# A change to a kernel

A Trainium2 kernel in raw Bass. Each change is traced through the code before it is run; then its result is given, and at the end why.

## The inputs

From the reference program:

~~~python
D_MODEL = 1024
BATCH = 1
SEQ = 256
DEPTH = 4
CHUNK = 64
N_MIXERS = 3
N_A = (DEPTH + 2) // 3
N_B = (DEPTH + 1) // 3
N_C = DEPTH // 3
D_FF = 2816
EPS = 1e-6
NEG_INF = -1e30
HEADS_A = 16
HEAD_DIM_A = D_MODEL // HEADS_A
LEFT_CHUNKS = 8
BAND = (LEFT_CHUNKS + 1) * CHUNK
REL_CLIP = 128
GMLP_CHUNK = 128
D_GATE = D_MODEL
GMLP_GROUPS = 8
GMLP_GROUP_DIM = D_GATE // GMLP_GROUPS
HEADS_C = 8
HEAD_DIM_C = D_MODEL // (2 * HEADS_C)
Q_BLOCK = 128
DEPTH_2 = 2
MEM_LEN = 256
NEG_INF_2 = -1e30
FORCE_SCORE = 1e4
CONV_CH = 512
CONV_WIDTH = 31
NSA_HEADS = 8
NSA_KV_GROUPS = 2
NSA_HEAD_DIM = 64
CMP_BLOCK = 32
CMP_STRIDE = 16
CMP_HIDDEN = 256
SLC_BLOCK = 64
N_SELECT = 16
WINDOW = 512
NSA_QBLOCK = 64
MLA_HEADS = 4
Q_RANK = 384
KV_RANK = 256
QK_NOPE = 128
QK_ROPE = 64
V_DIM = 128
ROPE_THETA = 10000.0
ATTN_QBLOCK = 128
REL_BUCKETS = 32
REL_MAX_DIST = 128
XATTN_HEADS = 4
XATTN_HEAD_DIM = 128
FFN_HIDDEN = -(-8 * D_MODEL // (3 * 256)) * 256
_drawn_inputs = setup_inputs
def setup_inputs(seed=0):
    out = dict(first_inputs(seed))
    for name, value in second_inputs(seed + 1).items():
        if name != "x":
            out[name + "_2"] = value
    return out
def setup_inputs(seed=0):
    import zlib
    import numpy as np
    out = dict(_drawn_inputs(seed))
    spreads = {}
    factors = {'b_ln_g': 3.661,
     'b_ln_b': 3.528,
     'rel_bias_2': 8.0,
     'norm_mix_2': 8.0,
     'norm_xattn_2': 8.0,
     'norm_mem_2': 8.0,
     'norm_ffn_2': 6.562,
     'norm_final_2': 2.704,
     'conv_b_2': 7.538,
     'conv_ln_g_2': 8.0,
     'conv_ln_b_2': 8.0,
     'cmp_pos_k_2': 8.0,
     'cmp_w1_k_2': 4.474,
     'cmp_b1_k_2': 8.0,
     'cmp_w2_k_2': 4.443,
     'cmp_b1_v_2': 8.0,
     'mla_norm_q_2': 8.0,
     'mla_norm_kv_2': 8.0}
    for name, (base, spread) in spreads.items():
        noise = np.random.default_rng([zlib.crc32(name.encode()), seed]).standard_normal(out[name].shape)
        drawn = base * np.exp(spread * noise) if base else spread * noise
        out[name] = jnp.asarray(drawn.astype(out[name].dtype))
    for name, factor in factors.items():
        out[name] = (out[name] * factor).astype(out[name].dtype)
    return out
~~~

## The kernel

This version passes the check below. Parts that the changes do not touch are left out, as marked.

~~~python
import math
from contextlib import ExitStack
import concourse.bass as bass
from concourse import mybir
F32 = mybir.dt.float32
F32R = mybir.dt.float32r
I32 = mybir.dt.int32
ALU = mybir.AluOpType
ACT = mybir.ActivationFunctionType
AX = mybir.AxisListType
P = 128
S = 256
NT = S // P
D = 1024
KD = D // P
DEPTH = 4
DEPTH2 = 2
D_FF = 2816
KF = D_FF // P
GROUPS_F = 1 + (D_FF - 256) // 512
# ... lines 21 to 25 left out
DH = 64
# ... lines 27 to 34 left out
CMP_STRIDE = 16
# ... lines 36 to 40 left out
NOPE = 128
ROPE = 64
# ... lines 43 to 51 left out
RING = 9
LOADS = 6
SLOT = 2048
# ... lines 55 to 57 left out
    def __init__(self, sem, reached, step=1):
        self.sem, self.reached, self.step, self.count = sem, reached, step, 0
    def next(self, key):
        self.count += self.step
        self.reached[key] = self.count
        return self.step
    def also(self, key):
        self.reached[key] = self.count
    def at(self, key):
        return self.reached.get(key, 1)
    def has(self, key):
        return key in self.reached
# ... lines 70 to 72 left out
    def take(self, pe, key):
        i = self.which[self.n % len(self.which)]
        self.n += 1
        if i in self.owner:
            for reader in self.readers:
                if reader.has(self.owner[i]):
                    pe.wait_ge(reader.sem, reader.at(self.owner[i]))
        self.owner[i] = key
        self.taken[key] = i
        return self.tiles[i]
    def of(self, key):
        return self.tiles[self.taken.get(key, 0)]
# ... lines 85 to 87 left out
        while bank in [self.which[(self.n + k) % len(self.which)] for k in range(n)]:
            self.n += 1
class Split:
    def __init__(self, high, low):
        self.high, self.low = high, low
    def __getitem__(self, i):
        return Split(self.high[i], self.low[i])
# ... lines 95 to 101 left out
def weight_chunks(w):
    out = []
    def cols(key, m, c0, n, each=256):
# ... lines 105 to 119 left out
        at = 0
# ... lines 121 to 130 left out
    for i in range(DEPTH):
        ffn(("ff1", i), w["ff1_w_in"][i], w["ff1_w_out"][i])
        kind, j = i % 3, i // 3
# ... lines 134 to 142 left out
    for l in range(DEPTH2):
# ... lines 144 to 156 left out
        for c in range(6):
            halves((*L, "merge", c), w_in, (COL_MERGE + c * 512, 512))
            if c in (1, 2):
                gate = [out.pop() for _ in range(2)][::-1]
# ... lines 161 to 181 left out
def build(nc, w, out, plan, stop=None):
# ... lines 183 to 188 left out
    for n, one in enumerate(whole):
# ... lines 190 to 198 left out
    with ExitStack() as ctx:
        def sb(name, shape, dt=F32):
            return ctx.enter_context(nc.sbuf_tensor("sb_" + name, shape, dt))
        def signal(name, step=1):
            return Signal(ctx.enter_context(nc.semaphore(name)), plan.setdefault(name, {}), step)
        fold = sb("fold", [P, 2, CMP_STRIDE])
        minus_half = sb("minus_half", [P, 16])
        mean_sq = sb("mean_sq", [P, 16])
        rstd = sb("rstd", [P, 16])
        lam = sb("lam", [P, 8])
        ssum = sb("ssum", [P, 8])
        with nc.sbuf_tensor("sb_parts", [P, RING, SLOT], F32R) as parts_of:
            ring_parts = parts_of
        ring = sb("ring", [P, RING, SLOT])
# ... lines 213 to 218 stand in the diff
        gain_row = [sb(f"gain_row{i}", [P, D]) for i in range(2)]
        o_rows = sb("o_rows", [P, NT, D])
        ident = sb("ident", [P, P])
        gT = sb("gT", [P, 3, P])
        convwT = sb("convwT", [P, 2, P])
        subln = sb("subln", [P, P])
        cosb = sb("cosb", [P, NT, 32])
        sinb = sb("sinb", [P, NT, 32])
        tmp = sb("tmp", [P, 512])
        sc = sb("sc", [P, 3, 2 * S])
        prT = sb("prT", [P, 2, 2 * S])
# ... lines 230 to 235 stand in the diff
        row_factors = sc[:, 1, 0:S]
        diag = sc[:, 0, :].rearrange("p (n m) -> p n m", n=4)
        rtmp = o_rows[:, 0, :].rearrange("p (n m) -> p n m", n=4)
        line_dram = [nc.dram_tensor(f"line_dram{i}", [HEADS_A, 3 * P], F32).ap() for i in range(3)]
        with nc.sbuf_tensor("sb_hidden_high", [P, KF, S], F32R) as hid_high, \
                nc.sbuf_tensor("sb_hidden_low", [P, KF, S], F32R) as hid_low:
# ... lines 242 to 247 stand in the diff
        nmax = sb("nmax", [P, 3, 4])
        used = [0]
        def part(values, pattern=None, **dims):
# ... lines 251 to 254 left out
        used[0] = KF * S * 2
# ... lines 256 to 318 left out
        psum = [ctx.enter_context(nc.psum_tensor(f"bank{i}", [P, 512], F32)) for i in range(8)]
# ... lines 320 to 330 left out
        act_read = signal("act_read")
        dve_read = signal("dve_read")
        squared = signal("squared")
        high_ready = signal("high_ready")
        low_ready = signal("low_ready")
        dve_step = signal("dve_step")
        act_step = signal("act_step")
# ... lines 338 to 343 left out
        rstd_ready = signal("rstd_ready")
# ... lines 345 to 351 left out
        G, SB, TB, YB, SCORES, SUMMED = (Banks(psum, which, owner, taken, readers) for which in
# ... lines 353 to 356 left out
        chunk_end = plan.setdefault("chunk_end", {})
# ... lines 358 to 386 left out
        def gcol(key, k=0):
# ... lines 388 to 401 left out
        stages = []
# ... lines 403 to 415 left out
        def row_factor_of(st, t):
            return rstd[:, 2 + t:3 + t]
# ... lines 418 to 437 left out
        def halves(n, cols=slice(0, SLOT)):
# ... lines 439 to 490 left out
        def settle(eng, ins, sig, key=None):
            ins.then_inc(sig.sem, sig.next(key if key is not None else ("n", sig.count)))
            eng.wait_ge(sig.sem, sig.count)
# ... lines 494 to 584 left out
        def _(pe):
# ... lines 586 to 591 left out
            def mm(o, lhsT, rhs, start, stop):
                return nc.tensor.matmul(o, lhsT, rhs, start=start, stop=stop)
            def split_mm(o, lhsT, rhs, start, stop):
                for n, (a, b) in enumerate(three(lhsT, rhs)):
                    ins = mm(o, a, b, start and n == 0, stop and n == 2)
                return ins
# ... lines 598 to 695 left out
            def rows_gemm(ckeys, key, src, banks=None, before=None):
                if banks is None:
                    banks = [G.take(pe, (key, t)) for t in range(NT)]
# ... lines 699 to 715 left out
            def merged_output(st, ckeys, between):
                banks = []
# ... lines 718 to 737 left out
            def branch_gemm(st, name, n, src, take, between=None, n_high=None):
                L, key = ("l2", st[1]), (st, "y" + name)
                ckeys = [(*L, name, h) for h in range(2)]
                banks = [[take.take(pe, (key, t, h)) for h in range(2)] for t in range(NT)]
# ... lines 742 to 758 left out
            def tiled_output(st, turn_rest, take):
                ckeys = [(st, "out", c, h) for c in range(2) for h in range(2)]
                banks = []
# ... lines 762 to 783 left out
            def wide_gemm(st, ckeys, key, src, between=None, second=None):
                final = key[1] == "y"
                while awaited:
                    pe.wait_ge(dve_read.sem, dve_read.at(awaited.pop(0)))
                banks = [[((SB, TB)[t] if final else G).take(pe, (key, t, h)) for h in range(2)] for t in range(NT)]
                total = 2 * len(ckeys)
                def part_of(t, h, n, kk):
                    k = 2 * n + kk
                    return split_mm(banks[t][h][:, :], src[:, k, t * P:(t + 1) * P],
                                    view(ckeys[n])[:, kk, h * 512:(h + 1) * 512], k == 0, k == total - 1)
                def wait_for(n):
                    if st in ("ff1", "ff2", "ff3"):
                        pe.wait_ge(dve_read.sem, dve_read.at((key[0], "hid", (n + 1) // 2, (n + 1) % 2 if n else 0)))
                    arrived(ckeys[n])
                together = len(ckeys) - 2 if final else len(ckeys)
                for n in range(together):
                    if between and n == 4:
                        between()
                    if second and n == 1:
                        second()
                    wait_for(n)
                    for kk in range(2):
                        for t in range(NT):
                            for h in range(2):
                                ins = part_of(t, h, n, kk)
                    ins.then_inc(matmul_done.sem, matmul_done.next((key, "chunk", ckeys[n])))
                    chunk_end[ckeys[n]] = (key, "chunk", ckeys[n])
                if final:
                    for n in (together, together + 1):
                        wait_for(n)
                        chunk_end[ckeys[n]] = (key, 1, 1)
                    for t in range(NT):
                        for h in range(2):
                            for n in (together, together + 1):
                                for kk in range(2):
                                    if (t, h, n, kk) == (NT - 1, 1, together + 1, 1) and next_tile(key[0]):
                                        next_tile(key[0])()
                                    ins = part_of(t, h, n, kk)
# ... lines 822 to 847 stand in the diff
                for b in range(2 if g else 1):
                    bank = banks.take(pe, (st, "hid", g, b))
                    for c in range(2):
                        for t in range(NT):
                            ins = nc.tensor.transpose(bank[:, c * S + t * P:c * S + (t + 1) * P],
                                                      hid_f[:, t, (2 * b + c) * P:(2 * b + c + 1) * P], ident[:, :])
                    ins.then_inc(transposed.sem, transposed.next((st, "hid", g, b)))
            def attention(st, latent_inputs=None, tail=None, lead=None, lead_at=2):
                groups = groups_of(st)
                banks = {}
# ... lines 858 to 904 left out
            def turned_factors(st, n, c):
                pe.wait_ge(rstd_ready.sem, rstd_ready.at((n, 1)))
                bank = G.take(pe, (st, "factors"))
                for t in range(NT):
                    ins = nc.tensor.transpose(bank[:, t * P:(t + 1) * P], rstd[:, c + t:c + t + 1].broadcast_to([P, P]), ident[:, :])
                ins.then_inc(transposed.sem, transposed.next((st, "factors")))
# ... lines 911 to 947 left out
            def branches(st):
# ... lines 949 to 963 left out
                for c in range(6):
                    banks = None
                    if c in (1, 2):
# ... lines 967 to 969 left out
                        banks = [G.take(pe, ((st, "merge", c), t)) for t in range(NT)]
# ... lines 971 to 988 left out
                        ins.then_inc(matmul_done.sem, matmul_done.next((st, "hid", v)))
                    if c == 3:
                        pe.wait_ge(small_loaded.sem, small_loaded.at(st))
                        pe.wait_ge(act_read.sem, act_read.at((st, "hid", 1)))
# ... lines 993 to 1052 left out
            def memory(st):
                L = ("l2", st[1])
                turned_factors(st, (st, "mem"), 8)
                awaited.extend(((st, "mem"), b) for b in range(KD // 2))
# ... lines 1057 to 1061 left out
                awaited.extend(((st, "norm"), 1, b) for b in range(KD // 2))
# ... lines 1063 to 1074 left out
                for t in range(NT):
                    if t == 1:
                        turned_tile((st, "oT"), 1, o_rows, FOUR, range(2))
                    banks = [(TB, SB)[t].take(pe, ((st, "y"), t, h)) for h in range(2)]
# ... lines 1079 to 1090 left out
            def set_up():
# ... lines 1092 to 1099 left out
                pe.wait_ge(dve_step.sem, dve_step.at("onehot"))
# ... lines 1101 to 1107 left out
        def _(act):
            def copy(o, i, scale=1.0):
                return nc.scalar.activation(o, i, ACT.Copy, scale=scale)
# ... lines 1111 to 1118 left out
            def ahead(key, by=AHEAD):
                while split_to[0] <= min(chunk_index[key] + by, last_chunk):
                    n = split_to[0]
                    split_to[0] += 1
                    if whole[n]:
                        continue
                    act.wait_ge(slot_loaded[n % LOADS].sem, slot_loaded[n % LOADS].at(chunks[n][0]))
                    m = high_after[n]
                    if m is not None:
                        act.wait_ge(matmul_done.sem, matmul_done.at(chunk_end.get(chunks[m][0])))
                    nc.scalar.activation(halves(n, slice(0, filled(n))).high, ring[:, raw_in[n], 0:filled(n)], ACT.Copy) \
                        .then_inc(high_ready.sem, high_ready.next(n))
# ... lines 1131 to 1139 stand in the diff
                for b in range(nk // 2):
                    act.wait_ge(transposed.sem, transposed.at((n, t, b)))
                    for kt in (2 * b, 2 * b + 1):
                        ins = copy(dst.high[:, kt, t * P:(t + 1) * P], turned_norm(n, t, kt), gain(kt))
                    ins.then_inc(act_step.sem, act_step.next((n, t, b)))
            def x_squares(st, t):
                for h in range(2):
                    act.wait_ge(x_ready.sem, x_ready.at((st, t, h)))
                    squares(x[:, t, h * 512:(h + 1) * 512], 4 + 2 * t + h, (norm_after(st), t, h))
            def turn(st):
                follows = norm_after(st)
                plain = bool(follows) and follows != "final" and in_rows(follows[0])
                for t in range(NT):
                    if plain and t == 1 and st not in gain_for:
                        norm_high(follows[0], 0)
                    for h in range(2):
                        if plain and (t, h) == (1, 1) and st in gain_for:
                            norm_high(follows[0], 0)
# ... lines 1158 to 1164 stand in the diff
                        x_squares(st, t)
                if plain:
                    for t in range(NT):
# ... lines 1168 to 1170 left out
            def columns(n, gain, dst, nk=KD):
                for b in range((nk + 1) // 2):
                    act.wait_ge(transposed.sem, transposed.at((n, b)))
                    bank = G.of((n, b))
                    for kt in range(2 * b, min(2 * b + 2, nk)):
                        ins = copy(dst(kt).high, bank[:, (kt % 2) * S:(kt % 2 + 1) * S], gain(kt) if gain else 1.0)
                    ins.then_inc(act_step.sem, act_step.next((n, b)))
            def stage_before_ended(st):
                act.wait_ge(x_ready.sem, x_ready.at((stages[stages.index(st) - 1], NT - 1, 1)))
            def ffn(st):
                norm_high(st, 1)
                for t in range(NT):
                    ahead((st, "first", t))
                    act.wait_ge(matmul_done.sem, matmul_done.at((st, "up", 0, t)))
                    act.wait_ge(rstd_ready.sem, rstd_ready.at(((st, "norm"), t)))
# ... lines 1186 to 1206 stand in the diff
            def hidden_high(st, g):
                for b in range(2 if g else 1):
                    act.wait_ge(transposed.sem, transposed.at((st, "hid", g, b)))
                    k = 2 * (2 * g - 1 + b) if g else 0
                    copy(hidT.high[:, k:k + 2, :], G.of((st, "hid", g, b))[:, :].rearrange("p (c s) -> p c s", c=2)) \
                        .then_inc(act_step.sem, act_step.next((st, "hid", g, b)))
            def head_squares(st, t, b):
                act.wait_ge(dve_read.sem, dve_read.at((st, "o", t, b)))
                for m in range(2):
                    squares_free()
                    c = (2 * b + m) * P
                    ins = nc.scalar.activation(xn[:, 0, 512:640], o_rows[:, t, c:c + P], ACT.Square,
                                               accum_out=ssum[:, 2 * b + m:2 * b + m + 1])
                    ins.then_inc(squared.sem, squared.next((st, "subln", t, b)))
            def attention(st, lead=None):
                groups = groups_of(st)
                differential = st[0] == "mix" and st[1] % 3 == 2
                for i in range(len(groups) + 2):
# ... lines 1225 to 1240 left out
                    if i < len(groups):
# ... lines 1242 to 1244 left out
                        for j, u in enumerate(g["units"]):
# ... lines 1246 to 1248 left out
                            ins = nc.scalar.activation(part_of, part_of, ACT.Exp, scale=-1.0, bias=nmax[:, i % 3, j:j + 1],
                                                       accum_out=sums[:, u["t"], u["col"]:u["col"] + 1])
                            if g["apart"] or j == g["n"] - 1:
                                ins.then_inc(weighed.sem, weighed.next((st, i, j)))
            def mixer(st):
# ... lines 1254 to 1265 left out
                if i % 3 == 1:
# ... lines 1267 to 1272 left out
                    for c in (2, 3, 0, 1):
                        if c == 1:
                            spatial_columns()
                        for t in range(NT):
                            ahead((st, "in", c, t))
                            act.wait_ge(matmul_done.sem, matmul_done.at(((st, "in", c), t)))
                            if c == 2:
                                act.wait_ge(rstd_ready.sem, rstd_ready.at(((st, "norm"), t)))
                            dst = (u_rows if c < 2 else g_rows)[:, t, (c % 2) * 512:(c % 2) * 512 + 512]
# ... lines 1282 to 1285 left out
                else:
                    for c in range(2):
                        ahead((st, "in", 4 + c, 0))
                        act.wait_ge(matmul_done.sem, matmul_done.at(((st, "v", c), 0)))
                        act.wait_ge(rstd_ready.sem, rstd_ready.at(((st, "norm"), 0)))
# ... lines 1291 to 1307 left out
            def branches(st):
# ... lines 1309 to 1336 left out
                for t in range(NT):
                    act.wait_ge(dve_read.sem, dve_read.at(((st, "rest", 1), t)))
                    for n, (c0, c1) in enumerate(((R_CQ, R_CKV), (R_CKV, R_KPE))):
                        squares_free()
                        nc.scalar.activation(junk[:, 0:c1 - c0], rest[:, t, c0:c1], ACT.Square,
                                             accum_out=ssum[:, 2 * n + t:2 * n + t + 1]) \
# ... lines 1343 to 1374 left out
                        act.wait_ge(matmul_done.sem, matmul_done.at((st, "hid", v)))
# ... lines 1376 to 1378 left out
                        ins.then_inc(act_read.sem, act_read.next((st, "hid", v)))
                    if c == 4:
                        columns((st, "latT"), latent_gain(l), lambda k: oT[:, k, :], 5)
                nc.scalar.activation(lam[:, 7:8], lam[:, 6:7], ACT.Silu).then_inc(act_step.sem, act_step.next((st, "silu")))
# ... lines 1383 to 1485 left out
        def _(pool):
            def step(ins, key=None):
                settle(pool, ins, pool_step, key)
            def power(key, c0, n):
                pool.wait_ge(mean_ready.sem, mean_ready.at(key))
                pool.tensor_tensor(rstd[:, c0:c0 + n], mean_sq[:, c0:c0 + n], minus_half[:, 0:n], ALU.pow) \
                    .then_inc(rstd_ready.sem, rstd_ready.next(key))
# ... lines 1493 to 1508 left out
            for st in stages:
                follows = norm_after(st)
                plain = bool(follows) and follows != "final" and in_rows(follows[0])
                kind, i = st
# ... lines 1513 to 1517 left out
                if kind == "mix" and i % 3 == 2:
                    pool.wait_ge(rstd_ready.sem, rstd_ready.count)
                    pool.wait_ge(dve_read.sem, dve_read.at(((st, "norm"), 1, 3)))
# ... lines 1521 to 1527 left out
                if kind == "l2":
                    pool.wait_ge(rstd_ready.sem, rstd_ready.count)
                    pool.wait_ge(dve_read.sem, dve_read.at(((st, "norm"), 1, 3)))
# ... lines 1531 to 1538 left out
                    pool.wait_ge(dve_read.sem, dve_read.at(((st, "conv low"), 1)))
# ... lines 1540 to 1554 left out
        def _(dve):
# ... lines 1556 to 1559 left out
            def ahead(key, by=AHEAD):
                while split_to[0] <= min(chunk_index[key] + by, last_chunk):
                    n = split_to[0]
                    split_to[0] += 1
                    if whole[n]:
                        continue
                    dve.wait_ge(high_ready.sem, high_ready.at(n))
                    both = halves(n, slice(0, filled(n)))
                    V.tensor_tensor(both.low, ring[:, raw_in[n], 0:filled(n)], both.high.bitcast(F32), ALU.subtract) \
                        .then_inc(low_ready.sem, low_ready.next(n))
# ... lines 1570 to 1574 left out
            def mean_of_halves(n, t, c, s0, key, factor=1.0, between=None):
                f2 = factor ** 2
                dve.wait_ge(squared.sem, squared.at((n, t, 0)))
# ... lines 1578 to 1580 left out
                dve.wait_ge(squared.sem, squared.at((n, t, 1)))
                V.scalar_tensor_tensor(mean_sq[:, c:c + 1], ssum[:, s0 + 1:s0 + 2], 1.0 / (D * f2), mean_sq[:, c:c + 1],
                                       ALU.mult, ALU.add).then_inc(mean_ready.sem, mean_ready.next(key))
# ... lines 1584 to 1586 left out
            def row_factor(n, t):
                mean_of_halves(n, t, 2 + t, 4 + 2 * t, (n, t))
                dve.wait_ge(rstd_ready.sem, rstd_ready.at((n, t)))
                V.tensor_scalar(diag[:, t, :], ident[:, :], rstd[:, 2 + t:3 + t], None, ALU.mult) \
                    .then_inc(rows_ready.sem, rows_ready.next((n, t)))
            def turn(st, between=None):
                factor = 1.0 if st[0] == "mix" else 0.5
# ... lines 1594 to 1596 left out
                for t in range(NT):
                    if gkey:
                        n = gain_n[gkey]
                        dve.wait_ge(gain_loaded[n % 2].sem, gain_loaded[n % 2].at(gkey))
# ... lines 1601 to 1608 stand in the diff
                                norm_low(follows[0], 0)
                        mean_of_halves(st, t, t, 2 * t, (st, "post", t), factor, first_half)
                        times_gain(1)
                        if t == 1 and follows and follows != "final" and follows[0][0] != "xattn" and not plain:
                            norm_low(follows[0], 0)
                        dve.wait_ge(rstd_ready.sem, rstd_ready.at((st, "post", t)))
                    if plain and not gkey and t == 1:
                        norm_low(follows[0], 0)
                    for h in range(2):
                        half = slice(h * 512, (h + 1) * 512)
                        bank, key = output(st, t, h)
                        if gkey:
                            dve.wait_ge(dve_read.sem, dve_read.at(key))
                            V.scalar_tensor_tensor(x[:, t, half], xn[:, t, half], rstd[:, t:t + 1], x[:, t, half], ALU.mult, ALU.add) \
# ... lines 1623 to 1629 stand in the diff
                    if not gkey and t == 1 and follows and follows != "final" and follows[0][0] != "xattn" and not plain:
                        norm_low(follows[0], 0)
                    if gkey and t == NT - 1:
# ... lines 1633 to 1635 left out
                    if norm_after(st) == "final":
                        mean_of_halves("final", t, 2 + t, 4 + 2 * t, ("final", t))
                        dve.wait_ge(rstd_ready.sem, rstd_ready.at(("final", t)))
# ... lines 1639 to 1648 left out
            def columns(n, gain, dst, nk=KD):
                for b in range((nk + 1) // 2):
                    dve.wait_ge(act_step.sem, act_step.at((n, b)))
# ... lines 1652 to 1661 left out
                tile_low((st, "norm"), t, lambda kt: gcol(gain_before(st), kt), normed_into(st))
            def tile_low(n, t, gain, dst, nk=KD):
                for b in range(nk // 2):
                    dve.wait_ge(act_step.sem, act_step.at((n, t, b)))
                    for kt in (2 * b, 2 * b + 1):
                        d = dst[:, kt, t * P:(t + 1) * P]
                        if gain:
                            ins = V.scalar_tensor_tensor(d.low, turned_norm(n, t, kt), gain(kt), d.high.bitcast(F32),
                                                         ALU.mult, ALU.subtract)
                        else:
                            ins = V.tensor_tensor(d.low, turned_norm(n, t, kt), d.high.bitcast(F32), ALU.subtract)
                    ins.then_inc(dve_read.sem, dve_read.next((n, t, b)))
            def ffn(st):
                norm_low(st, 1)
                row_mean(st, 1)
# ... lines 1677 to 1704 stand in the diff
            def hidden_low(st, g):
                for b in range(2 if g else 1):
                    dve.wait_ge(act_step.sem, act_step.at((st, "hid", g, b)))
                    k = 2 * (2 * g - 1 + b) if g else 0
                    V.tensor_tensor(hidT.low[:, k:k + 2, :], G.of((st, "hid", g, b))[:, :].rearrange("p (c s) -> p c s", c=2),
                                    hidT.high[:, k:k + 2, :].bitcast(F32), ALU.subtract) \
                        .then_inc(dve_read.sem, dve_read.next((st, "hid", g, b)))
            def attention(st, evacuate, tail=None, lead=None, factors_read=None):
                groups = groups_of(st)
                for i in range(len(groups) + 4):
                    if lead and i == 2:
                        lead()
                    if i < len(groups):
# ... lines 1718 to 1724 left out
                        for j in range(g["n"]):
                            cols = slice(j * g["kn"], (j + 1) * g["kn"])
# ... lines 1727 to 1749 left out
            def even(st, n, c0, rows=o_rows):
                def f(acc, bank):
                    _, _, t, b = acc
                    cols = slice(c0 + b * n, c0 + (b + 1) * n)
# ... lines 1754 to 1759 left out
            def differential(st):
                factor = 1.0 - (0.8 - 0.6 * math.exp(-0.3 * st[1]))
                open_heads = []
                def mean_of_heads(t, b):
                    dve.wait_ge(squared.sem, squared.at((st, "subln", t, b)))
# ... lines 1765 to 1767 left out
                def normed(t, b):
                    dve.wait_ge(rstd_ready.sem, rstd_ready.at((st, "subln", t, b)))
# ... lines 1770 to 1796 left out
                def combine(t, b, n, first, second):
                    cols = inv[:, t, 4 * b:4 * b + 2 * n]
# ... lines 1799 to 1807 left out
            def sparse(st):
                def f(acc, bank):
                    _, _, t, br = acc
                    cols = inv[:, t, 8 * br:8 * br + 8]
# ... lines 1812 to 1814 left out
                    if br == 0:
                        dve.wait_ge(act_step.sem, act_step.at((st, "gates")))
# ... lines 1817 to 1821 left out
                    if br:
                        ins = V.tensor_tensor(o, o, tmp[:, :], ALU.add)
                        if br == 2:
                            settle(dve, ins, rows_ready, (st, "o", t))
# ... lines 1826 to 1828 left out
            def distances(c):
                if c == 1:
                    dve.wait_ge(pool_step.sem, pool_step.at("distances"))
                    step(V.scalar_tensor_tensor(relC, relC, -1.0, relC, ALU.mult, ALU.max))
# ... lines 1833 to 1841 stand in the diff
                if i % 3 == 1:
                    def spatial_columns():
                        for b in (1, 3):
# ... lines 1845 to 1859 left out
                    dve.wait_ge(rstd_ready.sem, rstd_ready.at((st, "ln")))
# ... lines 1861 to 1887 left out
                else:
                    row_mean(st, 1)
                    for c in range(2):
# ... lines 1891 to 1893 left out
                        dve.wait_ge(rstd_ready.sem, rstd_ready.at(((st, "norm"), 1)))
# ... lines 1895 to 1919 left out
            def merge(st, name, n, t, halves=range(2)):
# ... lines 1921 to 1923 left out
                for h in halves:
                    dve.wait_ge(matmul_done.sem, matmul_done.at((k, t, h)))
                    bank = G.of((k, t, h))
                    gate = gate_half[2 * n + h][:, t, :]
# ... lines 1928 to 2101 left out
            def memory(st):
# ... lines 2103 to 2123 left out
                dve.wait_ge(rstd_ready.sem, rstd_ready.at(((st, "norm"), 1)))
# ... lines 2125 to 2161 left out
            def set_up_rest():
# ... lines 2163 to 2177 left out
                dve.wait_ge(act_step.sem, act_step.at("lambda"))
# ... lines 2179 to 2191 left out
def kernel(**inputs):
    import numpy as np
    import concourse.bacc as bacc
# ... lines 2195 to 2201 stand in the diff
            arrays[f"in_{name}_dram"] = a
            args[name] = nc.dram_tensor(f"in_{name}_dram", a.shape, mybir.dt.from_np(a.dtype), kind="ExternalInput").ap()
        out = nc.dram_tensor("out_0_dram", (1, S, D), F32, kind="ExternalOutput").ap()
        build(nc, args, out, plan, STOP)
    return run_bass_kernel_spmd(nc, [arrays], core_ids=[0]).results[0]["out_0_dram"]
~~~

## The check

Each version is built for the chip and then run in the instruction-level simulator with its race detector on. The run must end, and the outputs must be finite and agree with the reference within bounds. A version can fail by a data race, a semaphore race, a deadlock, NaN or inf, wrong values, a read of memory that it has not written, or a refusal by the build. The simulator fills memory that was never written with NaN and refuses most reads of bytes that still belong to an earlier tile. The race detector takes semaphore waits and drains, with what follows from them, as order. Queue order serves between TensorE's matmuls and transposes, except in the row-tile case below; on another engine it does not order a compute instruction's write after an earlier compute instruction's read, whatever the distance. It also counts as data races, when nothing orders them, two engines on one PSUM bank and 32-partition quadrant, reads included; two matmuls from different row tiles of one tiling mode into one bank and quadrant; and two Pool instructions in which different Q7 cores both read or both write the same 16 partitions, the cores being counted from each operand's start partition. A wait on an engine's compute instruction covers its earlier compute instructions. Most reads of SBUF or PSUM bytes last written under another tensor's name are refused, padding included.

## Change 1, to the kernel above

~~~diff
--- before.py
+++ after.py
@@ -213,6 +213,8 @@
         x = sb("x", [P, NT, D])
         with nc.sbuf_tensor("sb_latent_kv", [P, 2, KD * S], F32) as latent_of:
             latent_kv = latent_of
+        with nc.sbuf_tensor("sb_hT_both", [P, 2, KD * S], F32R) as both_of:
+            hT_both = both_of
         hT = Split(sb("hT_high", [P, KD, S], F32R), sb("hT_low", [P, KD, S], F32R))
         oT = Split(sb("oT_high", [P, KD, S], F32R), sb("oT_low", [P, KD, S], F32R))
         xn = sb("xn", [P, NT, D])
@@ -230,6 +232,7 @@
         sums = sb("sums", [P, NT, 32])
         inv = sb("inv", [P, NT, 32])
         silu = prT
+        silu_columns = prT[:, :, :].rearrange("p a (b s) -> p (a b) s", b=2)
         hid_f = sc
         tmp2 = xn[:, 1, 512:1024]
         junk = prT[:, 0, :]
@@ -242,6 +245,7 @@
             hidT = Split(hid_high, hid_low)
         AR = 13988
         arena = sb("arena", [P, AR])
+        halves_f = sb("halves_f", [P, 8, S])
         valid = sb("valid", [P, NT])
         stats = sb("stats", [P, 2, 6])
         moments = sb("moments", [P, NT, 2])
@@ -822,26 +826,34 @@
                             ins.then_inc(matmul_done.sem, matmul_done.next((key, t, h)))
             def ffn(st):
                 first_rows(st, [(st, "first", h) for h in range(2)], lambda t: (st, "up", 0, t))
+                turned_factors(st, (st, "norm"), 2)
+                for t in range(NT):
+                    for b in range(KD // 2):
+                        pe.wait_ge(dve_read.sem, dve_read.at(((st, "norm"), t, b)))
                 for g in range(1, GROUPS_F):
                     for kind in ("gate", "up"):
-                        banks = [G.take(pe, (st, kind, g, t)) for t in range(NT)]
+                        banks = [(YB if kind == "gate" else G).take(pe, (st, kind, g, j)) for j in range(4)]
                         for h in range(2):
                             ckey = (st, kind, g, h)
                             arrived(ckey)
                             s = view(ckey)
-                            for t in range(NT):
+                            for j in range(4):
+                                cols = slice(j * P, (j + 1) * P)
                                 for k in range(4):
-                                    ins = split_mm(banks[t][:, :], hT[:, 4 * h + k, t * P:(t + 1) * P], s[:, k, :],
-                                                   h == 0 and k == 0, h == 1 and k == 3)
+                                    kt = 4 * h + k
+                                    if kt:
+                                        mm(banks[j][:, 0:S], s.low[:, k, cols], hT.high[:, kt, :], False, False)
+                                    ins = mm(banks[j][:, :], s.high[:, k, cols], hT_both[:, :, kt * S:(kt + 1) * S], kt == 0, kt == KD - 1)
+                                    if kt == 0:
+                                        ins = mm(banks[j][:, 0:S], s.low[:, k, cols], hT.high[:, kt, :], False, False)
                                 if h == 1:
-                                    ins.then_inc(matmul_done.sem, matmul_done.next((st, kind, g, t)))
+                                    ins.then_inc(matmul_done.sem, matmul_done.next((st, kind, g, j)))
                             if h == 0:
                                 ins.then_inc(matmul_done.sem, matmul_done.next((st, kind, g, "half")))
-                            chunk_end[ckey] = (st, kind, g, 1 if h else "half")
-                            if kind == "gate" and h == 0:
-                                turned_hidden(st, g - 1, YB)
-                wide_gemm(st[0], [(st, "out", m) for m in range(KF // 2)], (st, "y"), hidT, set_up if st == stages[0] else None,
-                          lambda: turned_hidden(st, GROUPS_F - 1, G))
+                            chunk_end[ckey] = (st, kind, g, 3 if h else "half")
+                            if g == 1 and kind == "gate" and h == 0:
+                                turned_hidden(st, 0, G)
+                wide_gemm(st[0], [(st, "out", m) for m in range(KF // 2)], (st, "y"), hidT, set_up if st == stages[0] else None)
             def turned_hidden(st, g, banks):
                 for t in range(NT):
                     pe.wait_ge(dve_read.sem, dve_read.at((st, "up", g, t)))
@@ -1131,9 +1143,9 @@
             def squares_free():
                 if squared.count:
                     act.wait_ge(squared.sem, squared.count)
-            def squares(src, c, key):
+            def squares(src, c, key, factor=1.0):
                 squares_free()
-                nc.scalar.activation(junk, src, ACT.Square, accum_out=ssum[:, c:c + 1]).then_inc(squared.sem, squared.next(key))
+                nc.scalar.activation(junk, src, ACT.Square, scale=factor, accum_out=ssum[:, c:c + 1]).then_inc(squared.sem, squared.next(key))
             def norm_high(st, t):
                 tile_high((st, "norm"), t, lambda kt: gcol(gain_before(st), kt), normed_into(st))
             def tile_high(n, t, gain, dst, nk=KD):
@@ -1158,7 +1170,7 @@
                         if st in gain_for:
                             bank, done = output(st, t, h)
                             act.wait_ge(matmul_done.sem, matmul_done.at(done))
-                            squares(bank[:, :], 2 * t + h, (st, t, h))
+                            squares(bank[:, :], 2 * t + h, (st, t, h), 1.0 if st[0] == "mix" else row_factor_of(st, t))
                     if t == 1 and follows and follows != "final" and follows[0][0] != "xattn" and not plain:
                         norm_high(follows[0], 0)
                     if follows and not plain:
@@ -1186,21 +1198,61 @@
                     squares_free()
                     nc.scalar.activation(silu[:, t, 0:S], G.of((st, "up", 0, t))[:, 0:S], ACT.Silu, scale=row_factor_of(st, t)) \
                         .then_inc(act_read.sem, act_read.next((st, "up", 0, t)))
+                def low_half(kind, g, j):
+                    act.wait_ge(matmul_done.sem, matmul_done.at((st, kind, g, j)))
+                    last_read = (kind, g, j - 2) if j > 1 else ("gate", g, j + 2) if kind == "up" else ("up", g - 1, j + 2)
+                    if last_read[1]:
+                        act.wait_ge(dve_read.sem, dve_read.at((st, *last_read)))
+                    copy(halves_f[:, j % 2, :], G.of((st, kind, g, j))[:, S:2 * S]).then_inc(act_read.sem, act_read.next((st, kind, g, j)))
+                def silu_of(g, j):
+                    act.wait_ge(dve_step.sem, dve_step.at((st, "summed gate", g, j)))
+                    if g == 1:
+                        act.wait_ge(dve_read.sem, dve_read.at((st, "up", 0, 1)))
+                    else:
+                        act.wait_ge(dve_step.sem, dve_step.at((st, "hidden", g - 1, j)))
+                    nc.scalar.activation(silu_columns[:, j, :], halves_f[:, 2 + j % 2, :], ACT.Silu) \
+                        .then_inc(act_step.sem, act_step.next((st, "silu", g, j)))
+                def high_of(g, j):
+                    act.wait_ge(dve_step.sem, dve_step.at((st, "hidden", g, j)))
+                    copy(hidT.high[:, 4 * g - 2 + j, :], halves_f[:, 4 + j % 2, :]) \
+                        .then_inc(act_step.sem, act_step.next((st, "hid high", g, j)))
                 for g in range(1, GROUPS_F):
                     ahead((st, "gate", g, 0))
-                    hidden_high(st, g - 1)
+                    if g == 1:
+                        hidden_high(st, 0)
+                    else:
+                        low_half("up", g - 1, 0)
+                        low_half("up", g - 1, 1)
+                        high_of(g - 1, 0)
                     ahead((st, "gate", g, 1))
-                    for t in range(NT):
-                        act.wait_ge(matmul_done.sem, matmul_done.at((st, "gate", g, t)))
-                        act.wait_ge(dve_read.sem, dve_read.at((st, "up", g - 1, t)))
-                        nc.scalar.activation(silu[:, t, :], G.of((st, "gate", g, t))[:, :], ACT.Silu, scale=row_factor_of(st, t)) \
-                            .then_inc(act_read.sem, act_read.next((st, "gate", g, t)))
-                    for h in range(2):
-                        ahead((st, "up", g, h))
+                    if g > 1:
+                        low_half("up", g - 1, 2)
+                        high_of(g - 1, 1)
+                        low_half("up", g - 1, 3)
+                        high_of(g - 1, 2)
+                        high_of(g - 1, 3)
+                    ahead((st, "up", g, 0))
+                    low_half("gate", g, 0)
+                    low_half("gate", g, 1)
+                    silu_of(g, 0)
+                    low_half("gate", g, 2)
+                    silu_of(g, 1)
+                    ahead((st, "up", g, 1))
+                    low_half("gate", g, 3)
+                    silu_of(g, 2)
+                    silu_of(g, 3)
                 for m in range(KF // 2 - 1):
                     ahead((st, "out", m))
                     if m == 0:
-                        hidden_high(st, GROUPS_F - 1)
+                        low_half("up", GROUPS_F - 1, 0)
+                        low_half("up", GROUPS_F - 1, 1)
+                        high_of(GROUPS_F - 1, 0)
+                    if m == 1:
+                        low_half("up", GROUPS_F - 1, 2)
+                        high_of(GROUPS_F - 1, 1)
+                        low_half("up", GROUPS_F - 1, 3)
+                        high_of(GROUPS_F - 1, 2)
+                        high_of(GROUPS_F - 1, 3)
                     if m == 4 and st == stages[0]:
                         set_up()
                 turn(st)
@@ -1601,8 +1653,12 @@
                         def times_gain(h):
                             half = slice(h * 512, (h + 1) * 512)
                             bank, key = output(st, t, h)
-                            V.tensor_tensor(xn[:, t, half], bank[:, :], gain_row[n % 2][:, half], ALU.mult) \
-                                .then_inc(dve_read.sem, dve_read.next(key))
+                            if st[0] == "mix":
+                                ins = V.tensor_tensor(xn[:, t, half], bank[:, :], gain_row[n % 2][:, half], ALU.mult)
+                            else:
+                                ins = V.scalar_tensor_tensor(xn[:, t, half], bank[:, :], row_factor_of(st, t), gain_row[n % 2][:, half],
+                                                             ALU.mult, ALU.mult)
+                            ins.then_inc(dve_read.sem, dve_read.next(key))
                         def first_half():
                             times_gain(0)
                             if plain and t == 1:
@@ -1623,7 +1679,11 @@
                                 .then_inc(x_ready.sem, x_ready.next((st, t, h)))
                         else:
                             dve.wait_ge(matmul_done.sem, matmul_done.at(key))
-                            settle(dve, V.tensor_tensor(x[:, t, half], x[:, t, half], bank[:, :], ALU.add), dve_read, key)
+                            if st[0] == "ff3":
+                                ins = V.scalar_tensor_tensor(x[:, t, half], bank[:, :], row_factor_of(st, t), x[:, t, half], ALU.mult, ALU.add)
+                            else:
+                                ins = V.tensor_tensor(x[:, t, half], x[:, t, half], bank[:, :], ALU.add)
+                            settle(dve, ins, dve_read, key)
                             tick(x_ready, (st, t, h))
                     if between and t == 0:
                         between()
@@ -1677,28 +1737,59 @@
                 for t in range(NT):
                     ahead((st, "first", t))
                     dve.wait_ge(act_read.sem, act_read.at((st, "up", 0, t)))
-                    dve.wait_ge(rstd_ready.sem, rstd_ready.at(((st, "norm"), t)))
-                    V.scalar_tensor_tensor(hid_f[:, t, 0:S], G.of((st, "up", 0, t))[:, S:2 * S], row_factor_of(st, t),
-                                           silu[:, t, 0:S], ALU.mult, ALU.mult) \
+                    V.tensor_tensor(hid_f[:, t, 0:S], G.of((st, "up", 0, t))[:, S:2 * S], silu[:, t, 0:S], ALU.mult) \
                         .then_inc(dve_read.sem, dve_read.next((st, "up", 0, t)))
+                factors_in(st, halves_f[:, 6, :])
+                def gate_sum(g, j):
+                    dve.wait_ge(act_read.sem, act_read.at((st, "gate", g, j)))
+                    if (g, j) > (1, 1):
+                        dve.wait_ge(act_step.sem, act_step.at((st, "silu", *((g, j - 2) if j > 1 else (g - 1, j + 2)))))
+                    one = halves_f[:, 2 + j % 2, :]
+                    settle(dve, V.tensor_tensor(one, G.of((st, "gate", g, j))[:, 0:S], halves_f[:, j % 2, :], ALU.add),
+                           dve_read, (st, "gate", g, j))
+                    V.tensor_tensor(one, one, halves_f[:, 6, :], ALU.mult).then_inc(dve_step.sem, dve_step.next((st, "summed gate", g, j)))
+                def up_sum(g, j):
+                    dve.wait_ge(act_read.sem, act_read.at((st, "up", g, j)))
+                    one = halves_f[:, 4 + j % 2, :]
+                    settle(dve, V.tensor_tensor(one, G.of((st, "up", g, j))[:, 0:S], halves_f[:, j % 2, :], ALU.add),
+                           dve_read, (st, "up", g, j))
+                    dve.wait_ge(act_step.sem, act_step.at((st, "silu", g, j)))
+                    V.tensor_tensor(one, one, silu_columns[:, j, :], ALU.mult).then_inc(dve_step.sem, dve_step.next((st, "hidden", g, j)))
+                def low_of(g, j):
+                    dve.wait_ge(act_step.sem, act_step.at((st, "hid high", g, j)))
+                    d = hidT[:, 4 * g - 2 + j, :]
+                    ins = V.tensor_tensor(d.low, halves_f[:, 4 + j % 2, :], d.high.bitcast(F32), ALU.subtract)
+                    settle(dve, ins, dve_read, (st, "hid", g, j // 2) if j % 2 else (st, "hid part", g, j))
+                def first_sums(g):
+                    up_sum(g, 0)
+                    up_sum(g, 1)
+                    low_of(g, 0)
+                def last_sums(g):
+                    up_sum(g, 2)
+                    low_of(g, 1)
+                    up_sum(g, 3)
+                    low_of(g, 2)
+                    low_of(g, 3)
                 for g in range(1, GROUPS_F):
                     ahead((st, "gate", g, 0))
-                    hidden_low(st, g - 1)
+                    if g == 1:
+                        hidden_low(st, 0)
+                    else:
+                        first_sums(g - 1)
                     ahead((st, "gate", g, 1))
-                    for h in range(2):
-                        ahead((st, "up", g, h))
-                    for t in range(NT):
-                        dve.wait_ge(act_read.sem, act_read.at((st, "gate", g, t)))
-                        dve.wait_ge(matmul_done.sem, matmul_done.at((st, "up", g, t)))
-                        V.scalar_tensor_tensor(hid_f[:, t, :], G.of((st, "up", g, t))[:, :], row_factor_of(st, t), silu[:, t, :],
-                                               ALU.mult, ALU.mult) \
-                            .then_inc(dve_read.sem, dve_read.next((st, "up", g, t)))
+                    if g > 1:
+                        last_sums(g - 1)
+                    ahead((st, "up", g, 0))
+                    for j in range(3):
+                        gate_sum(g, j)
+                    ahead((st, "up", g, 1))
+                    gate_sum(g, 3)
                     if st == stages[0] and g in (1, 2):
                         (set_up_lines if g == 1 else set_up_angles)()
                 for m in range(KF // 2 - 1):
                     ahead((st, "out", m))
-                    if m == 0:
-                        hidden_low(st, GROUPS_F - 1)
+                    if m < 2:
+                        (first_sums, last_sums)[m](GROUPS_F - 1)
                     if m == 4 and st == stages[0]:
                         set_up_rest()
                 turn(st)
@@ -1833,9 +1924,9 @@
                 else:
                     for h in range(4 * (c - 2), 4 * (c - 1)):
                         step(V.tensor_scalar(relC[:, h, :], relC[:, h, :], -(DH ** 0.5) * 2.0 ** (-8.0 * (h + 1) / HEADS_C), None, ALU.mult))
-            def factors_in(st):
+            def factors_in(st, dst=row_factors):
                 dve.wait_ge(transposed.sem, transposed.at((st, "factors")))
-                settle(dve, V.tensor_copy(row_factors, G.of((st, "factors"))[:, 0:S]), dve_read, (st, "factors"))
+                settle(dve, V.tensor_copy(dst, G.of((st, "factors"))[:, 0:S]), dve_read, (st, "factors"))
             def mixer(st):
                 i = st[1]
                 norm_low(st, 1)
@@ -2195,7 +2286,7 @@
     from concourse.bass_utils import run_bass_kernel_spmd
     plan = {}
     for _ in range(3):
-        nc = bacc.Bacc("TRN2", target_bir_lowering=False, num_devices=1)
+        nc = bacc.Bacc("TRN2", target_bir_lowering=False, num_devices=1, dynamic_dma_scratch_size=128)
         arrays, args = {}, {}
         for name in _INS:
             a = np.ascontiguousarray(inputs[name])
~~~

### Trace

1. The hunks, in order.
- `hT_both` [P, 2, KD*S] F32R is allocated in a `with` that closes at once, just before `hT`.
- `silu_columns`: a [P, 4, S] view of `prT`.
- `halves_f` [P, 8, S]: new SBUF tensor, 8 KiB per partition.
- PE `ffn`: adds `turned_factors` and waits on all of hT. Groups 1 to 5 now take 4 banks each (YB for gate, G for up), with weights stationary and `hT_both` / `hT.high` moving. `turned_hidden` remains only for g=0, from G.
- ACT `squares`: adds a scale. `turn` passes `row_factor_of`.
- ACT `ffn`: `low_half`, `silu_of`, `high_of` use `halves_f` slots 0 to 5.
- DVE `times_gain` and the ff3 add: the row factor is applied at the output.
- DVE `ffn`: `gate_sum`, `up_sum`, `low_of`, and factors copied into slot 6.
- `factors_in` gets a `dst`.
- `dynamic_dma_scratch_size=128`.

2. Constants. KF = 22 and GROUPS_F = 1 + 2560//512 = 6, so g runs 1 to 5. The index `4*g-2+j` runs from 2 (g=1, j=0) to 21 (g=5, j=3), and `hidden_high(st, 0)` covers 0 and 1. All 22 columns of hidT are written.

3. Address of `hT_both`. Its row is 2·8·256·4 = 16384 bytes. It is freed on leaving the `with`, as is `latent_of` before it. `sb("hT_high")` and `sb("hT_low")` follow at 8192 bytes each. So `hT_both[:, 0]` overlays `sb_hT_high` and `hT_both[:, 1]` overlays `sb_hT_low`. The slice `hT_both[:, :, kt*S:(kt+1)*S]` is [P, 2, 256], 512 moving columns into one [P, 512] bank, which is a legal size.

4. Who writes those bytes under the name `sb_hT_both`? The writers of the normed input are:
- `tile_high`: `copy(dst.high[:, kt, t*P:(t+1)*P], ...)`.
- `tile_low`: writes `d.low`.

Both take `dst = normed_into(st)`. Its definition is left out, but the diff does not touch it and `hT_both` is a new name, so it cannot refer to it. `hT` is still built as `Split(sb("hT_high", ...), sb("hT_low", ...))`, and the old ffn read `hT[:, 4*h+k, ...]`, so the writes land under `sb_hT_high` and `sb_hT_low`. In the whole diff `hT_both` appears twice: the allocation and the moving operand of `mm`. No instruction writes it.

The check states that most reads of bytes last written under another tensor's name are refused. The first such read is the first feed-forward stage, g=1, "gate", h=0, j=0, kt=0: `mm(banks[0][:, :], s.high[:, 0, cols], hT_both[:, :, 0:256], True, False)`. Those bytes were last written as `sb_hT_high` and `sb_hT_low`. If the overlay did not fall as in step 3, they would belong to another tensor or be unwritten, with the same class of failure. The read is issued on every schedule that reaches g=1.

5. Can the build refuse first, or an earlier instruction fail?
- Space. `halves_f` adds 8192 bytes, and the scratch setting goes to 128. The Trainium skill's page "SBUF — State Buffer" gives 16 KiB per partition for the descriptor scratch out of 224 KiB, so about 16 KiB comes back against 8 KiB added. The total is not formed here.
- The Pool lines that might issue DMAs and need that scratch are left out.
- Operands. `scalar_tensor_tensor(xn, bank, row_factor, gain_row)` has one PSUM tensor input and an SBUF pointer scalar. `gate_sum` and `up_sum` read one PSUM and one SBUF input. `scale=row_factor_of(st, t)` is a [P, 1] fp32 pointer. The matmul operands are F32R on both sides. All are legal.
- `YB.take` is now called four times per group. The bank lists of `Banks` are left out. With fewer than four banks, a later j would wait on readers of an earlier j before any matmul of the group is issued, but the printed lines do not show that count.

6. Instructions before the read in step 4. `turned_factors(st, (st, "norm"), 2)` waits `rstd_ready.at(((st,"norm"),1))`, takes a G bank and transposes `rstd[:, 2]` and `rstd[:, 3]`. DVE `factors_in` waits `transposed` (st, "factors") and settles on `dve_read` under that key, which later `take` calls honour. PE then waits `dve_read` for ((st,"norm"), t, b), which `norm_low(st, 1)` posts at the top of DVE `ffn`, with no dependence on later PE work. No cycle forms before g=1.

7. Accumulation. At kt=0 the 512-column matmul has `start=True`. The skill's page "PSUM — Partial Sum Buffer" says this clears the bank's written bits and sets them on the columns written. The low·high matmul into 0:S then adds. Columns 0:S collect high·high plus low·high, and S:2S collect high·low. `stop` falls on the last matmul at kt=7. The sums are right in form.

8. Slots of `halves_f`.
- `low_half("gate",1,0)` has last_read ("up",0,2), which is skipped since index 0 is false; slot 0 is fresh.
- j=2 waits `dve_read` (gate,1,0), the settled add that read slot 0.
- `low_half("up",g,0)` waits (gate,g,2), and `low_half("gate",2,1)` waits (up,1,3).
- `gate_sum(1,2)` waits silu (1,0) before it rewrites slot 2, and `gate_sum(2,0)` waits silu (1,2).
- `up_sum(g,2)` rewrites slot 4 after `low_of(g,0)`, which waited "hid high" and settled.
- `up_sum(g,3)` follows the settled `low_of(g,1)`.
- The bank is read by ACT and then DVE, ordered by `act_read`.
- `silu_of(1,0)` waits (up,0,1) before overwriting `silu` in `prT`.

The slot waits hold for the first, middle and last trips.

9. `wide_gemm` waits. For n > 0, `wait_for(n)` uses ("hid", (n+1)//2, (n+1)%2). For n=1 this is ("hid",1,0), posted by `low_of(1,1)` and covering columns 2 and 3. For n=10 it is ("hid",5,1), posted by `low_of(5,3)` and covering 20 and 21. The keys match the columns.

10. Row factor. The up half now omits the factor in both g=0 and g≥1, and it is applied once at the output, in `squares` and `times_gain`, or in the ff3 add. The gate half gets it through slot 6 before Silu. By linearity of the down projection the values agree. `rstd[:, 2+t]` is rewritten for the next norm only through `mean_ready`, posted by DVE after its reads for that t.

11. Weighing. Steps 6 to 10 close on printed waits. Step 5 shows no refusal from printed lines. The fault of step 4 is certain on every schedule and is met at the first g=1 gate matmul of the first feed-forward stage, ahead of all the new slot traffic. The forecast is a refused read of `hT_both`, whose bytes were last written under the names `sb_hT_high` and `sb_hT_low`.

Verdict before the run: it reads memory that it has not written, or goes out of bounds (chance of passing: 12 in 100).

### Result

The version read memory that it had not written, or went out of bounds.

~~~text
RuntimeError: Attempt to read data for sbuf tensor sb_hT_both (id: 16) accessed memory that's potentially conflicting with
  - sb_hT_high (line 201, 
~~~

## Trying a fix

Step 4 found this fault: the refused read is of `sb_hT_both` (id 16), and line 201 belongs to the conflicting `sb_hT_high`; the message is cut there. A repair that keeps the 512-column matmul needs one owner name, so `hT` becomes two views of a live `hT_both`.

~~~diff
--- before.py
+++ after.py
@@ -214,7 +214,7 @@
         with nc.sbuf_tensor("sb_latent_kv", [P, 2, KD * S], F32) as latent_of:
             latent_kv = latent_of
-        with nc.sbuf_tensor("sb_hT_both", [P, 2, KD * S], F32R) as both_of:
-            hT_both = both_of
-        hT = Split(sb("hT_high", [P, KD, S], F32R), sb("hT_low", [P, KD, S], F32R))
+        hT_both = sb("hT_both", [P, 2, KD * S], F32R)
+        hT = Split(hT_both[:, 0, :].rearrange("p (k s) -> p k s", s=S),
+                   hT_both[:, 1, :].rearrange("p (k s) -> p k s", s=S))
         oT = Split(sb("oT_high", [P, KD, S], F32R), sb("oT_low", [P, KD, S], F32R))
         xn = sb("xn", [P, NT, D])
~~~

Every access through `hT` and the moving operand now carry the name `sb_hT_both`, at the same 16384 bytes per partition, so the space total and the overlay by `latent_kv` stay as they were. Risks are left-out lines that need `hT.high` as a tensor rather than a view, and faults the early stop hid, such as the bank count of `YB` or a race over `halves_f`. The printed waits close, so a pass is more likely than not. Chance of passing: 80 in 100.

The patched version passed the check.

The pass confirms that one live tensor, with `hT` as views of it, removes the refusal, and that the left-out users of `hT` accept views. By the printed shapes the addresses and instructions stay the same, so the patch changes the names that the check compares and mends nothing that a chip would meet if the overlay fell as computed. What it adds is that the overlay no longer rests on allocation order. No order is added and the 512-column matmul is kept. The patched version was not run on a chip. No printed line needs the same mend.

## Why change 1 failed

The rule is the check's own: most reads of bytes last written under another tensor's name are refused, even where the bytes hold the right values. Before the change, `split_mm` read `hT` under the two names that `tile_high` and `tile_low` wrote, so the question did not arise.

With the overlay as computed, the PE's `dve_read` waits on `((st, "norm"), t, b)` order the read after the writes, so likely only the checker objects; not run on a chip.

The trace in hindsight. The forecast was right, and step 4 decided it. Some side claims are false or too wide as written, and none bears on the verdict. Step 6 credits `norm_low(st, 1)` with all the `((st, "norm"), t, b)` keys, but it posts only t=1; t=0 comes from `norm_low(follows[0], 0)` in the `turn` of the stage before, and for the first stage from lines left out. Step 8 calls slot 0 of `halves_f` fresh at g=1, which holds only in the first `ffn`; in later ones the earlier stage's `up_sum` has read it. Step 10 sends the whole gate half through slot 6, but at g=0 the gate gets its factor from `scale=row_factor_of(st, t)` in the ACT Silu. Step 11 puts the refused read ahead of all the new slot traffic; that leaves out slot 6, whose copy in `factors_in` no printed wait holds behind that matmul. Step 3 assumed that `hT_high` and `hT_low` reuse the freed space; the message confirms the first and is cut before any second name. Step 4 rested on the left-out `normed_into`. The patched version differs from the failing one only in the allocation and the views, so its pass settles, in the simulator, the doubts of step 5 on space, `dynamic_dma_scratch_size=128` and four takes from `YB`, and supports steps 7 and 9, the agreement of values in step 10 and the slot waits of step 8.

To carry over. When a change lays one SBUF tensor over the bytes of others, find for each read under one name who last wrote those bytes, and under which name. Where data written through the halves is read through a joint view, or the reverse, make them slices of one tensor.
